# A change to a kernel

A Trainium2 kernel in raw Bass. Each change is traced through the code before it is run; then its result is given, and at the end why.

## The inputs

From the reference program:

~~~python
D_MODEL = 2048
BATCH = 1
SEQ = 256
DEPTH = 1
HEAD_DIM = 128
ATTN_WIDTH = 3 * D_MODEL // 4
N_ATTN_HEADS = ATTN_WIDTH // HEAD_DIM
ATTN_GROUPS = ((128, 1), (512, 4), (2048, 16))
N_GROUPS = len(ATTN_GROUPS)
HEADS_PER_GROUP = N_ATTN_HEADS // N_GROUPS
ATTN_OUT_WIDTH = HEADS_PER_GROUP * HEAD_DIM
BAND = 128
ROPE_THETA = 10000.0
POOL_WIDTH = D_MODEL // 4
POOL_WINDOWS = (2, 4, 8, 16)
POOL_GROUP = POOL_WIDTH // len(POOL_WINDOWS)
IN_WIDTH = 3 * ATTN_WIDTH + POOL_WIDTH + 2 * D_MODEL
PEER_HEADS = 8
PEER_QUERY_DIM = 256
PEER_HALF = PEER_QUERY_DIM // 2
PEER_N_KEYS = 128
PEER_N_EXPERTS = PEER_N_KEYS * PEER_N_KEYS
PEER_TOPK = 16
PEER_CHUNK = 128
EPS = 1e-6
CTX_LEN = 256
GRID_W = 64
DA_HEADS = 8
DA_HALF = HEAD_DIM // 2
MLA_HEADS = 8
MLA_NOPE = 128
MLA_ROPE = 64
MLA_V = 128
Q_RANK = 384
KV_RANK = 256
ROPE_DIM = 64
ROPE_BASE = 10000.0
D_FF = 5632
CONV_W = 3
N_MOD = 6
Q_BLOCK = 128
DA_WIDTH = DA_HEADS * HEAD_DIM
MLA_WIDTH = MLA_HEADS * MLA_V
def setup_inputs(seed=0):
    out = dict(first_inputs(seed))
    for name, value in second_inputs(seed + 1).items():
        if name != "x":
            out[name + "_2"] = value
    return out
def setup_inputs(seed=0):
    import zlib
    import numpy as np
    out = dict(_drawn_inputs(seed))
    spreads = {}
    factors = {'ada_b': 3.513,
     'norm1_g': 8.0,
     'pool_scale': 3.372,
     'norm2_g': 6.858,
     'final_g': 2.877,
     'norm1_w_2': 7.817,
     'q_norm_w_2': 8.0,
     'kv_norm_w_2': 8.0,
     'w_uq_2': 3.122,
     'lambda_q1_2': 4.538,
     'lambda_q2_2': 8.0,
     'lambda_k2_2': 8.0,
     'subln_w_2': 17.28,
     'norm2_w_2': 3.768,
     'conv_b_2': 8.0}
    for name, (base, spread) in spreads.items():
        noise = np.random.default_rng([zlib.crc32(name.encode()), seed]).standard_normal(out[name].shape)
        drawn = base * np.exp(spread * noise) if base else spread * noise
        out[name] = jnp.asarray(drawn.astype(out[name].dtype))
    for name, factor in factors.items():
        out[name] = (out[name] * factor).astype(out[name].dtype)
    return out
~~~

## The kernel

This version passes the check below. Parts that the changes do not touch are left out, as marked.

~~~python
from contextlib import ExitStack
import numpy as np
import concourse.bass as bass
from concourse import mybir
ALU = mybir.AluOpType
ACT = mybir.ActivationFunctionType
AX = mybir.AxisListType.X
F32 = mybir.dt.float32
F32R = mybir.dt.float32r
U32 = mybir.dt.uint32
P = 128
T = 256
D = 2048
KC = D // P
# ... lines 15 to 17 left out
HEADS = 12
# ... lines 19 to 27 left out
BLK = 16
NBLK = T // BLK
CTX = 256
TA = CTX + T
H2 = 8
SM_DA = 64 ** -0.5
SM_MLA = 192 ** -0.5
LAMBDA_INIT = 0.8 - 0.6
FF = 5632 // P
RING = 4
BANKS = 4
# ... lines 39 to 44 stand in the diff
for _name, _n in (("qk", 24), ("v", 12), ("gate", 36), ("branch", 8), ("wo", 16), ("wq", 16),
                  ("peer", 256), ("in2", 30), ("ukv", 2), ("uq", 4), ("wo2", 16), ("up", 88), ("down", 64)):
    TILES[_name] = _t
    _t += _n
OUTS = {}
# ... lines 50 to 53 left out
    OUTS[_name] = _t
    _t += _n
MIX_AFTER = 35
SPLIT, USED = {}, {}
_t = _n = 0
for _name, _tiles, _pieces, _outs in (("qk", 24, 4, 24), ("v", 12, 4, 12), ("peer", 256, 4, 256), ("q2", 8, 4, 8),
                                      ("k2", 8, 4, 8), ("v2", 8, 4, 8), ("c2", 6, 4, 6), ("up", 88, 4, 88),
                                      ("down", 64, 3, 16)):
    SPLIT[_name], USED[_name] = _t, _n
# ... lines 63 to 70 left out
N_CONST = _t
# ... lines 72 to 79 left out
N_VEC = _t
# ... lines 81 to 93 left out
        self.eng, self.sem, self.n, self.turn = eng, sem, 0, None
    def tick(self, ins):
        ins.then_inc(self.sem, 1)
        self.n += 1
# ... lines 98 to 103 left out
    def link(self, ins):
        self.tick(ins)
        self.sync()
# ... lines 107 to 110 left out
        base, _, per = self.turn
        assert self.n == per, (self.n, per)
        self.n, self.turn = base + per * turns, None
def build_program(nc, A, out):
    with ExitStack() as ctx:
        def sb(name, shape, dt=F32):
            return ctx.enter_context(nc.sbuf_tensor(name, shape, dt))
        def sem(name):
            return ctx.enter_context(nc.semaphore(name))
        hT = sb("hT", [P, KC, T])
        ring = sb("ring", [P, RING, D])
        const = sb("const", [P, N_CONST])
        vec = sb("vec", [P, N_VEC])
        mod1 = sb("mod1", [P, 96])
        mod2 = sb("mod2", [P, 96])
        modc = sb("modc", [P, 32])
        modt = sb("modt", [P, 16])
        coef = sb("coef", [P, KC])
        rs = sb("rs", [P, TA])
        small = sb("small", [P, 16])
        arena = sb("arena", [P, 105 * 256])
        ada = sb("ada", [P, 2, D])
        cb = sb("cb", [P, 2, D])
# ... lines 134 to 138 left out
        ps = ctx.enter_context(nc.psum_tensor("ps", [P, 8, 512], F32))
        gates_dram = nc.dram_tensor("gates_scratch", (NG, P, NBLK, 16 * BLK), F32, kind="Internal").ap()
        def room(kb, *shape, dt=F32):
            n = int(np.prod(shape))
            at = int(kb * 256)
            assert at + n <= 105 * 256, (kb, shape)
            v = arena[:, at:at + n]
            if dt is not F32:
                v = v.bitcast(dt)
            if len(shape) == 2:
                return v.rearrange("p (a b) -> p a b", a=shape[0])
            if len(shape) == 3:
                return v.rearrange("p (a b c) -> p a b c", a=shape[0], b=shape[1])
            return v
        def cst(name):
# ... lines 154 to 159 stand in the diff
        ga = room(52, KC, T)
# ... lines 161 to 165 left out
        rope_a = cbt[:, 0:512].rearrange("p (a b) -> p a b", a=2)
        rope_b = cbt[:, 512:1024].rearrange("p (a b) -> p a b", a=2)
        sc1 = cbt[:, 0:768].rearrange("p (a b) -> p a b", a=3)
        pt1 = cbt[:, 768:1536]
        mixw = cbt[:, 1536:2048].rearrange("p (a b) -> p a b", a=4)
        XL1, XH1 = split_room("x_low_1", 52, KC, T), split_room("x_high_1", 68, KC, T)
        W1 = split_room("w_parts_1", 84, PIECES, 2, PB * P)
        pq = room(16, KC, T)
        keys = room(32, KC, NKEY)
# ... lines 175 to 182 stand in the diff
        topf = room(90, KC, TOPK)
# ... lines 184 to 190 left out
        idT = room(96, 3, T)
# ... lines 192 to 200 left out
        X2L, X2H = split_room("x2_low", 81, KC, TA), split_room("x2_high", 49, KC, TA)
        W2 = split_room("w_parts_2", 113, PIECES, 2, PB * P)
        q2 = room(0, H2, T)
        k2 = room(8, H2, TA)
        v2 = room(24, 4, H2 * P)
        cq = room(40, 3, T)
        ckv = room(43, 2, TA)
        kr = room(47, TA)
# ... lines 209 to 211 left out
        kn = room(72, H2, TA)
# ... lines 213 to 220 stand in the diff
        WF = split_room("w_parts_ff", 76, PIECES, 2, PB * P)
        gp = [const[:, 264 * j:264 * j + T + 2] for j in range(2)]
# ... lines 223 to 241 left out
        w_slot = [sem(f"w_slot{j}") for j in range(RING)]
        acc_full = sem("acc_full")
        acc_free = sem("acc_free")
        a_slot = [sem(f"a_slot{j}") for j in range(2)]
        a_free = sem("a_free")
        x_in = sem("x_in")
        c_in = sem("c_in")
        const_in = sem("const_in")
        keys_in = sem("keys_in")
# ... lines 251 to 256 stand in the diff
        squared = sem("squared")
# ... lines 258 to 262 left out
        rotated = sem("rotated")
        roped = sem("roped")
        s_ready = sem("s_ready")
        max_ready = sem("max_ready")
        exp_ready = sem("exp_ready")
        p_ready = sem("p_ready")
        pt_ready = sem("pt_ready")
        pt_copied = sem("pt_copied")
        o_ready = sem("o_ready")
        o_copied = sem("o_copied")
# ... lines 273 to 281 left out
        oh_dve = sem("oh_dve")
        oh_pool = sem("oh_pool")
        g_full = sem("g_full")
        g_copied = sem("g_copied")
# ... lines 286 to 289 left out
        lam_exp = sem("lam_exp")
# ... lines 291 to 300 left out
        lo_ready = sem("lo_ready")
        piece_used = sem("piece_used")
# ... lines 303 to 307 left out
        def _(sp):
            def load(slot, src, made, n=D, split=None):
# ... lines 310 to 313 left out
                sp.dma_start(ring[:, slot % RING, 0:n], src).then_inc(w_slot[slot % RING], 16)
            def stream(name, src, count, n=D, o_name=None):
                o = OUTS[o_name or name]
# ... lines 317 to 327 stand in the diff
                for u in range(RING):
                    load(u, A["w_in"][i * RING + (RING + u)], None, split=i * (RING * PIECES) + (16 + PIECES * (u + 1)))
# ... lines 330 to 369 left out
            sp.wait_ge(out_done, 16)
        @block.gpsimd
        def _(pool_e):
# ... lines 373 to 402 stand in the diff
        def _(act):
            ch = Chain(act, act_done)
            def act_fn(*a, **k):
                return nc.scalar.activation(*a, **k)
# ... lines 407 to 423 left out
            def high(parts, stage_name, i, per, u, slot, n=PIECES * PB, at=0, pieces=PIECES):
                for j in range(pieces):
                    w = min(PB, n - PB * j) * P
                    used, full = at_free(stage_name, i, per, u, j)
                    if full is None:
                        act.wait_ge(piece_used, used)
                    else:
                        act.wait_ge(acc_full, full)
                    m = (pieces * u + j) % PIECES
                    act_fn(parts[:, m, 0, 0:w], ring[:, slot, j * PB * P:j * PB * P + w], ACT.Copy)\
                        .then_inc(hi_ready, 1)
# ... lines 435 to 443 left out
            with act.Fori(0, 24 // U) as i:
                for u in range(U):
                    tile_in("qk", i, U, u)
                    high(W1, "qk", i, U, u, u % RING)
# ... lines 448 to 464 stand in the diff
                o = OUTS["gate"] + k + (4 if k > MIX_AFTER else 0)
                act.wait_ge(acc_full, o + 1)
# ... lines 467 to 506 left out
            for tb in range(2):
                act.wait_ge(cand_ready, tb + 1)
                act_fn(ids[:, 2, :].rearrange("p (h k) -> p h k", h=EH), cv, ACT.Exp).then_inc(gate_exp, 1)
                act.wait_ge(ids_turned, tb + 1)
                act_fn(idT[:, :, tb * P:(tb + 1) * P], ps[:, 4, 0:3 * P].rearrange("p (a b) -> p a b", a=3),
                       ACT.Copy).then_inc(ids_copied, 1)
# ... lines 513 to 526 stand in the diff
            act_fn(cb[:, 0, :], cb[:, 0, :], ACT.Silu).then_inc(c_silu, 1)
            act_fn(cb[:, 1, :], cb[:, 1, :], ACT.Silu).then_inc(c_silu, 1)
# ... lines 529 to 548 left out
            def out_copy(o, to, n=T):
                act.wait_ge(acc_full, o + 1)
                src = ps[:, o % BANKS, 0:n]
                if len(to.shape) == 3:
                    src = src.rearrange("p (a b) -> p a b", a=to.shape[1])
                return act_fn(to, src, ACT.Copy)
# ... lines 555 to 564 stand in the diff
                        high(W2, name, i, 4, u, u)
                        if u:
                            take(i, u - 1)
# ... lines 568 to 574 stand in the diff
                    act.wait_ge(w_slot[tile % RING], 16 * (tile // RING + 1))
# ... lines 576 to 583 left out
            for n in range(16):
                to = kn[:, n, :] if n < 8 else vm[:, :, (n - 8) * P:(n - 7) * P]
                out_copy(OUTS["ukv"] + n, to, TA).then_inc(acc_free, 1)
# ... lines 587 to 618 stand in the diff
            act.wait_ge(sub_var, 1)
            act_fn(rs8, rs8, ACT.Sqrt).then_inc(sub_std, 1)
# ... lines 621 to 646 left out
        def _(pe):
            mm = nc.tensor.matmul
            ones, ident = cst("ones"), cst("ident")
            def bank(o):
                pe.wait_ge(acc_free, o + 1)
# ... lines 652 to 688 left out
            def split_tile(name, i, per, u, to, parts, high, low):
                for j in range(PIECES):
# ... lines 691 to 710 stand in the diff
            with pe.Fori(0, 24 // U) as i:
                for u in range(U):
                    pe.wait_ge(acc_free, i * U + (u + 1))
# ... lines 714 to 726 stand in the diff
                    pe.wait_ge(roped, 12)
# ... lines 728 to 800 left out
            for tb in range(2):
                pe.wait_ge(ids_ready, tb + 1)
                if tb:
                    pe.wait_ge(ids_copied, tb)
                for j in range(3):
                    ins = nc.tensor.transpose(ps[:, 4, j * P:(j + 1) * P], ids[:, j, :], ident)
# ... lines 807 to 818 stand in the diff
                for u in range(32):
                    pe.wait_ge(acc_free, i * 32 + (OUTS["peer"] + u + 1))
# ... lines 821 to 834 left out
            def loop_in2(name, turn):
                with pe.Fori(0, 2) as i:
                    for u in range(4):
                        pe.wait_ge(acc_free, i * 4 + (OUTS[name] + u + 1))
                        turn(i, u)
            loop_in2("q2", lambda i, u: split_tile("q2", i, 4, u, ps[:, u, 0:T], W2, lambda k: X2H[:, k, CTX:],
# ... lines 841 to 847 stand in the diff
                split_tile("c2", 0, 0, n, ps[:, o % BANKS, 0:TA - lo], W2, lambda k: X2H[:, k, lo:],
# ... lines 849 to 873 left out
            for n in range(13):
                if n >= 2:
                    pe.wait_ge(roped, 12 + n - 1)
                src, w = rope_step(n)
                mm(ps[:, 4 + n % 2, 0:w], cst("perm2"), src, start=True, stop=True).then_inc(rotated, 1)
            def s2(u):
# ... lines 880 to 903 stand in the diff
                pe.wait_ge(pt_copied, 8 + u + 1)
                if u >= 2:
# ... lines 906 to 918 stand in the diff
                    o2(s - 1)
# ... lines 920 to 951 left out
        def _(dve):
            ch = Chain(dve, dve_done)
            vv = nc.vector
            def ada_row(slot, wait, c_row, to):
                dve.wait_ge(a_slot[slot], wait)
# ... lines 957 to 963 stand in the diff
                dve.wait_ge(summed, i + 1)
# ... lines 965 to 974 left out
            dve.sem_inc(acc_free, BANKS)
            dve.sem_inc(lo_ready, 16)
# ... lines 977 to 984 stand in the diff
                for j in range(pieces):
                    w = min(PB, n - PB * j) * P
                    m = (pieces * u + j) % PIECES
                    dve.wait_ge(hi_ready, ready + j)
                    vv.tensor_tensor(parts[:, m, 1, 0:w], ring[:, slot, j * PB * P:j * PB * P + w],
                                     parts[:, m, 0, 0:w].bitcast(F32), ALU.subtract).then_inc(lo_ready, 1)
# ... lines 991 to 996 left out
            def shifted_lows(name, x, xh, xl, shift):
                for k in range(KC):
                    dve.wait_ge(shifted, before(name, "shifted") + k + 1)
                    vv.scalar_tensor_tensor(xl[:, k, :], x[:, k, :], shift[:, k:k + 1], xh[:, k, :].bitcast(F32),
# ... lines 1001 to 1008 stand in the diff
            norm("a1", hT, X, coef)
            lows(X, XH1, XL1, 0)
            with dve.Fori(0, 3) as i:
# ... lines 1012 to 1019 stand in the diff
                dve.wait_ge(rotated, rot_n + 1)
                ch.tick(vv.tensor_tensor(a, ps[:, bankn, 0:w].rearrange("p (a b) -> p a b", b=T), sin, ALU.mult))
                ch.link(vv.tensor_tensor(b, chunk, cos, ALU.mult))
                vv.tensor_tensor(chunk, a, b, ALU.add).then_inc(roped, 1)
                dve.wait_ge(roped, rot_n + 1)
# ... lines 1025 to 1035 stand in the diff
            ins.then_inc(zeroed, 1)
            def pool_rows():
                dve.wait_ge(acc_free, BANKS + OUTS["gate"] + 4)
# ... lines 1039 to 1054 left out
            for u in range(8):
# ... lines 1056 to 1074 left out
                for _ in range(3):
                    if at < 96:
# ... lines 1077 to 1083 stand in the diff
                for n in range(4):
# ... lines 1085 to 1122 left out
            for tb in range(2):
# ... lines 1124 to 1153 left out
                    .then_inc(ids_ready, 1)
# ... lines 1155 to 1166 stand in the diff
            def gated(i, u):
# ... lines 1168 to 1180 left out
            with dve.Fori(0, NG) as i:
                ch.enter(i, 39)
                for u in range(32):
# ... lines 1184 to 1188 left out
                    elif u > 16:
# ... lines 1190 to 1203 stand in the diff
                expert_out(i, 15)
                dve.wait_ge(acc_free, i * 32 + (BANKS + OUTS["peer"] + 32))
# ... lines 1206 to 1223 left out
            norm("q", cq, cq, vc("q_norm_w_2"))
# ... lines 1225 to 1236 stand in the diff
                m = w // T
                rope(n, 12 + n, 4 + n % 2, src, w, rope2[0][:, 0:m, :], rope2[1][:, 0:m, :],
# ... lines 1239 to 1259 stand in the diff
                                            ALU.mult, ALU.add).then_inc(p_ready, 1)
                else:
# ... lines 1262 to 1278 stand in the diff
            dve.sem_inc(h_ready, 1)
# ... lines 1280 to 1328 left out
            dve.sem_inc(h_ready, 1)
            norm("f2", hT, hT, vc("final_w_2"))
# ... lines 1331 to 1336 stand in the diff
def columns(v):
# ... lines 1338 to 1343 left out
    for qb, n in ((0, P), (1, T)):
# ... lines 1345 to 1364 left out
    low = p % 32 < 16
# ... lines 1366 to 1371 left out
def kernel(**inputs):
# ... lines 1373 to 1386 left out
    def wide(w, n):
# ... lines 1388 to 1394 stand in the diff
    uq_rope = np.concatenate([uq[:, :, P:], np.zeros((384, H2, 64), np.float32)], axis=2)
# ... lines 1396 to 1399 left out
    arrays = {
# ... lines 1401 to 1405 left out
        "const": constants(),
# ... lines 1407 to 1420 stand in the diff
        "w_up_2": tiled(up),
# ... lines 1422 to 1425 left out
    A = {k: nc.dram_tensor(f"in_{k}", v.shape, F32, kind="ExternalInput").ap() for k, v in arrays.items()}
# ... lines 1427 to 1430 left out
~~~

## The check

Each version is built for the chip and then run in the instruction-level simulator with its race detector on. The run must end, and the outputs must be finite and agree with the reference within bounds. A version can fail by a data race, a semaphore race, a deadlock, NaN or inf, wrong values, a read of memory that it has not written, or a refusal by the build. The simulator fills memory that was never written with NaN and refuses most reads of bytes that still belong to an earlier tile.

## Change 1, to the kernel above

~~~diff
--- before.py
+++ after.py
@@ -39,6 +39,7 @@
 U = 8
 PIECES = 4
 PB = 4
+OHT, OHB = 4, 4
 TWO = 2
 TILES = {}
 _t = 0
@@ -154,6 +155,7 @@
             return const[:, CONST[name][0]:CONST[name][1]]
         def vc(name):
             return vec[:, VEC[name][0]:VEC[name][1]]
+        ada0 = [room(16 + 8 * j, D) for j in range(8)]
         X = room(0, KC, T)
         qk = room(16, 24, T)
         v1 = room(40, 2, HEADS * P)
@@ -175,8 +177,8 @@
         score = [room(40, KC, NKEY), room(48, KC, NKEY)]
         cand = cb[:, 0, :].rearrange("p (h i) -> p h i", h=EH)
         eq = cb[:, 1, :].rearrange("p (h k j) -> p h k j", h=EH, k=TOPK)
-        oh1 = [room(56 + 8 * j, 8, P) for j in range(2)]
-        oh2 = [room(60 + 8 * j, 8, P) for j in range(2)]
+        oh1 = [room(56 + 4 * j, OHT, P) for j in range(OHB)]
+        oh2 = [room(58 + 4 * j, OHT, P) for j in range(OHB)]
         stage = [room(72 + 8 * j, P, BLK) for j in range(2)]
         topv = room(88, KC, TOPK)
         topi = room(89, KC, TOPK, dt=U32)
@@ -213,8 +215,8 @@
         qm = room(88, 2 * H2, T)
         mix = cb[:, :, :].rearrange("p a (b c) -> p (a b) c", c=T)
         adaf = ada[:, :, :].rearrange("p a b -> p (a b)")
-        prob = [adaf[:, 1024 * j:1024 * j + 1024].rearrange("p (a b) -> p a b", a=2) for j in range(2)]
-        wt2 = [adaf[:, 2048 + 512 * j:2560 + 512 * j] for j in range(2)]
+        prob = [adaf[:, 1024 * j:1024 * j + 1024].rearrange("p (a b) -> p a b", a=2) for j in range(3)]
+        wt2 = [adaf[:, 3072 + 512 * j:3584 + 512 * j] for j in range(2)]
         rs8 = room(0, H2, T)
         sq8 = room(8, H2, T)
         HH, HL = split_room("hidden_high", 32, FF, T), split_room("hidden_low", 92, FF, T)
@@ -251,6 +253,8 @@
         c2_in = sem("c2_in")
         ctx_in = sem("ctx_in")
         c_silu = sem("c_silu")
+        a0_slot = [sem(f"a0_slot{j}") for j in range(8)]
+        a0_used = sem("a0_used")
         zeroed = sem("zeroed")
         dve_done = sem("dve_done")
         act_done = sem("act_done")
@@ -317,11 +321,17 @@
                 with sp.Fori(0, count // U) as i:
                     for u in range(U):
                         load(u, src[i * U + u], i * U + (o + u + 1 - RING), n)
-            sp.dma_start(hT[:], A["x"]).then_inc(x_in, 16)
             sp.dma_start(cb[:, 0, :], A["c"]).then_inc(c_in, 16)
-            sp.dma_start(const[:], A["const"]).then_inc(const_in, 16)
-            sp.dma_start(vec[:], A["vec"]).then_inc(const_in, 16)
-            sp.dma_start(mixw, A["pool_mix"]).then_inc(const_in, 16)
+            for t in range(32):
+                if t >= 8:
+                    sp.wait_ge(a0_used, t - 7)
+                sp.dma_start(ada0[t % 8], A["ada"][t]).then_inc(a0_slot[t % 8], 16)
+                if t == 8:
+                    sp.dma_start(hT[:], A["x"]).then_inc(x_in, 16)
+                if t == 16:
+                    sp.dma_start(const[:], A["const"]).then_inc(const_in, 16)
+                    sp.dma_start(vec[:], A["vec"]).then_inc(const_in, 16)
+                    sp.dma_start(mixw, A["pool_mix"]).then_inc(const_in, 16)
             for u in range(RING):
                 load(u, A["w_in"][u], None)
             with sp.Fori(0, 36 // RING) as i:
@@ -373,30 +383,31 @@
             def ada_load(tile, slot, src):
                 pool_e.wait_ge(a_free, tile + 1)
                 pool_e.dma_start(ada[:, slot, :], src).then_inc(a_slot[slot], 16)
-            with pool_e.Fori(0, 48) as i:
+            pool_e.wait_ge(a0_used, 24)
+            with pool_e.Fori(0, 32) as i:
                 for u in range(2):
-                    ada_load(i * 2 + u, u, A["ada"][i * 2 + u])
+                    ada_load(i * 2 + u, u, A["ada"][i * 2 + (32 + u)])
             pool_e.wait_ge(o_ready, 8)
             pool_e.dma_start(keys, A["keys"]).then_inc(keys_in, 16)
             with pool_e.Fori(0, NBLK) as i:
-                for j in range(2):
-                    pool_e.wait_ge(oh_dve, i * 2 + (j + 1))
-                    tok = bass.ds(i * 16 + 8 * j, 8)
+                for j in range(OHB):
+                    pool_e.wait_ge(oh_dve, i * OHB + (j + 1))
+                    tok = bass.ds(i * 16 + OHT * j, OHT)
                     nc.gpsimd.tensor_tensor(
-                        oh2[j], oh2[j], idT[:, 2, tok].unsqueeze(2).broadcast_to([P, 8, P]), ALU.mult,
+                        oh2[j], oh2[j], idT[:, 2, tok].unsqueeze(2).broadcast_to([P, OHT, P]), ALU.mult,
                     ).then_inc(oh_pool, 1)
             pool_e.wait_ge(ids_ready, 2)
             pool_e.dma_start(cb[:, 0, :], A["c_2"]).then_inc(c2_in, 16)
             pool_e.dma_start(cb[:, 1, :], A["c_ctx_2"]).then_inc(c2_in, 16)
-            pool_e.wait_ge(g_full, TWO + 2 * NBLK)
-            pool_e.wait_ge(g_copied, TWO + 2 * NBLK)
+            pool_e.wait_ge(g_full, OHB + OHB * NBLK)
+            pool_e.wait_ge(g_copied, OHB + OHB * NBLK)
             pool_e.wait_ge(g_stored[0], 16 + 16 * NBLK // 2)
             pool_e.wait_ge(g_stored[1], 16 + 16 * NBLK // 2)
             with pool_e.Fori(0, NG) as i:
                 pool_e.wait_ge(at_ready, i * 16 + TWO)
                 pool_e.dma_start(G, gates_dram[i]).then_inc(g_in, 16)
                 for u in range(12):
-                    ada_load(i * 12 + (96 + u), u % 2, A["ada"][i * 12 + (96 + u)])
+                    ada_load(i * 12 + (64 + u), u % 2, A["ada"][i * 12 + (96 + u)])
             pool_e.wait_ge(h_ready, 2)
             pool_e.dma_start(ctxT, A["ctx"]).then_inc(ctx_in, 16)
         @block.scalar
@@ -448,17 +459,17 @@
                     if u:
                         qk_out(i, u - 1)
                 qk_out(i, U - 1)
-            def v_out(n):
-                o = OUTS["v"] + n
+            def v_out(m):
+                o = OUTS["v"] + 2 * m + 1
                 act.wait_ge(acc_full, o + 1)
-                act_fn(v1[:, :, n * P:(n + 1) * P], ps[:, o % BANKS, 0:T].rearrange("p (a b) -> p a b", a=2),
-                       ACT.Copy).then_inc(acc_free, 1)
+                act_fn(v1[:, :, m * T:(m + 1) * T], ps[:, o % BANKS, :].rearrange("p (a b) -> p a b", a=2),
+                       ACT.Copy).then_inc(acc_free, 2)
             for n in range(HEADS):
                 tile_in("v", 0, 0, n)
                 high(W1, "v", 0, 0, n, n % RING)
-                if n:
-                    v_out(n - 1)
-            v_out(HEADS - 1)
+                if n % 2 == 0 and n:
+                    v_out(n // 2 - 1)
+            v_out(HEADS // 2 - 1)
             act.wait_ge(zeroed, 1)
             act.wait_ge(const_in, 48)
             for k in range(36):
@@ -513,14 +524,11 @@
             with act.Fori(0, NBLK // 2) as i:
                 for j in range(2):
                     act.wait_ge(g_stored[j], i * 16 + 16)
-                    for hv in range(2):
-                        act.wait_ge(g_full, i * 4 + (TWO + 2 * j + hv + 1))
-                        for q in range(2):
-                            t0 = 8 * hv + 4 * q
-                            ins = act_fn(stage[j][:, :, t0:t0 + 4],
-                                         ps[:, 4 + 2 * hv + q, :].rearrange("p (t c) -> p c t", t=4), ACT.Copy)
-                        ins.then_inc(g_copied, 1)
-                    act.wait_ge(g_copied, i * 4 + (TWO + 2 * j + 2))
+                    for q in range(OHB):
+                        act.wait_ge(g_full, i * (2 * OHB) + (OHB + OHB * j + q + 1))
+                        act_fn(stage[j][:, :, OHT * q:OHT * q + OHT],
+                               ps[:, 4 + q, :].rearrange("p (t c) -> p c t", t=OHT), ACT.Copy).then_inc(g_copied, 1)
+                    act.wait_ge(g_copied, i * (2 * OHB) + (OHB + OHB * (j + 1)))
                     act.dma_start(gates_dram[:, :, i * 2 + j, :].rearrange("g p f -> p g f"),
                                   stage[j].rearrange("p (g c) t -> p g (c t)", g=NG)).then_inc(g_stored[j], 16)
             act.wait_ge(c2_in, 32)
@@ -555,10 +563,7 @@
             def out_loop(name, skip, to, n):
                 def take(i, u):
                     act.wait_ge(acc_full, i * 4 + (OUTS[name] + u + 1))
-                    place, src = to(i, u), ps[:, u % BANKS, 0:n]
-                    if name == "v2":
-                        src = src.rearrange("p (a b) -> p a b", a=4)
-                    act_fn(place, src, ACT.Copy).then_inc(acc_free, 1)
+                    act_fn(to(i, u), ps[:, u % BANKS, 0:n], ACT.Copy).then_inc(acc_free, 1)
                 with act.Fori(0, 2) as i:
                     for u in range(4):
                         act.wait_ge(w_slot[u], i * 16 + 16 * ((TILES["in2"] + skip + u) // RING + 1))
@@ -568,7 +573,18 @@
                     take(i, 3)
             out_loop("q2", 0, lambda i, u: q2[:, i * 4 + u, :], T)
             out_loop("k2", 8, lambda i, u: k2[:, i * 4 + u, :], TA)
-            out_loop("v2", 16, lambda i, u: v2[:, :, bass.ds(i * 512 + u * P, P)], TA)
+            def v2_out(i, m):
+                act.wait_ge(acc_full, i * 4 + (OUTS["v2"] + 2 * m + 2))
+                act_fn(v2[:, :, bass.ds(i * 512 + m * T, T)],
+                       ps[:, 2 * m:2 * m + 2, :].rearrange("p a (b c) -> p (a b) c", c=T), ACT.Copy)\
+                    .then_inc(acc_free, 2)
+            with act.Fori(0, 2) as i:
+                for u in range(4):
+                    act.wait_ge(w_slot[u], i * 16 + 16 * ((TILES["in2"] + 16 + u) // RING + 1))
+                    high(W2, "v2", i, 4, u, u)
+                    if u == 2:
+                        v2_out(i, 0)
+                v2_out(i, 1)
             for n in range(7):
                 if n < 6:
                     tile = TILES["in2"] + 24 + n
@@ -587,32 +603,34 @@
             for n in range(16):
                 out_copy(OUTS["uq"] + n, qm[:, n, :], T).then_inc(acc_free, 1)
             act.wait_ge(max_ready, 8 + 1)
-            act_fn(small[:, 8:10], small[:, 8:10], ACT.Exp).then_inc(lam_exp, 1)
+            act_fn(small[:, 12:14], small[:, 12:14], ACT.Exp).then_inc(lam_exp, 1)
             def stage_exp(u):
                 two = u < 16
                 act.wait_ge(max_ready, 8 + 1 + u + 1)
                 for j in range(2 if two else 1):
-                    ins = act_fn(prob[u % 2][:, j, :], ps[:, 2 * (u % 2) + j, :], ACT.Exp,
-                                 bias=small[:, 4 * (u % 2) + j:4 * (u % 2) + j + 1],
-                                 scale=SM_DA if two else SM_MLA,
-                                 accum_out=small[:, 4 * (u % 2) + 2 + j:4 * (u % 2) + 3 + j])
+                    c = 4 * (u % 3) + j
+                    ins = act_fn(prob[u % 3][:, j, :], ps[:, 2 * (u % 3) + j, :], ACT.Exp,
+                                 bias=small[:, c:c + 1], scale=SM_DA if two else SM_MLA,
+                                 accum_out=small[:, c + 2:c + 3])
                 ins.then_inc(exp_ready, 1)
             def stage_turn(u):
                 act.wait_ge(pt_ready, 8 + u + 1)
                 if u >= 2:
                     act.wait_ge(o_ready, 8 + u - 1)
-                act_fn(wt2[u % 2], ps[:, 4 + u % 2, :], ACT.Copy).then_inc(pt_copied, 1)
+                act_fn(wt2[u % 2], ps[:, 6, :], ACT.Copy).then_inc(pt_copied, 1)
             def stage_out(u):
                 head, qb = u // 2, u % 2
                 act.wait_ge(o_ready, 8 + u + 1)
-                act_fn(mix[:, head, qb * P:(qb + 1) * P], ps[:, 6 + u % 2, 0:P], ACT.Copy).then_inc(o_copied, 1)
-            for s in range(32 + 2):
+                act_fn(mix[:, head, qb * P:(qb + 1) * P], ps[:, 7, (u % 2) * P:(u % 2 + 1) * P], ACT.Copy)\
+                    .then_inc(o_copied, 1)
+            stage_exp(0)
+            for s in range(32 + 1):
+                if s + 1 < 32:
+                    stage_exp(s + 1)
                 if s < 32:
-                    stage_exp(s)
-                if 1 <= s <= 32:
-                    stage_turn(s - 1)
-                if s >= 2:
-                    stage_out(s - 2)
+                    stage_turn(s)
+                if s >= 1:
+                    stage_out(s - 1)
             act.wait_ge(o_copied, 8 + 16)
             for b in range(2):
                 act_fn(sq8[:, 4 * b:4 * b + 4, :], mix[:, 4 * b:4 * b + 4, :], ACT.Square).then_inc(sub_sq, 1)
@@ -691,20 +709,22 @@
                     ins = piece(to, parts, j, i * (per * PIECES) + (16 + SPLIT[name] + PIECES * u + j + 1),
                                 PB * j, PB, high, low, KC)
                     ins.then_inc(piece_used if j < PIECES - 1 else acc_full, 1)
-            def split_tokens_first(name, i, per, u, bank_n, parts, high, low, tbs):
-                for j in range(PIECES):
-                    pe.wait_ge(lo_ready, i * (per * PIECES) + (16 + SPLIT[name] + PIECES * u + j + 1))
-                    for tb in range(tbs):
-                        to, tok = ps[:, bank_n, tb * P:(tb + 1) * P], slice(tb * P, (tb + 1) * P)
-                        for b in range(PB):
-                            k = PB * j + b
-                            w_high, w_low = (parts[:, j, h, b * P:(b + 1) * P] for h in range(2))
-                            first = k == 0
-                            mm(to, high[:, k, tok], w_high, start=first and tb == 0, stop=False, skip_group_check=True)
-                            mm(to, low[:, k, tok], w_high, start=False, stop=False, skip_group_check=True)
-                            ins = mm(to, high[:, k, tok], w_low, start=False, stop=(k == KC - 1),
-                                     skip_group_check=True)
-                    ins.then_inc(piece_used if j < PIECES - 1 else acc_full, 1)
+            def split_values(name, i, per, m, bank_of, parts, high, low, tbs):
+                for t in range(2):
+                    u = 2 * m + t
+                    for j in range(PIECES):
+                        pe.wait_ge(lo_ready, i * (per * PIECES) + (16 + SPLIT[name] + PIECES * u + j + 1))
+                        for tb in range(tbs):
+                            to, tok = bank_of(tb), slice(tb * P, (tb + 1) * P)
+                            for b in range(2):
+                                k = 8 * t + 2 * j + b
+                                w_high, w_low = (parts[:, j, h, b * 2 * P:(b + 1) * 2 * P] for h in range(2))
+                                mm(to, high[:, k, tok], w_high, start=(k == 0 and tb % 2 == 0), stop=False,
+                                   skip_group_check=True)
+                                mm(to, low[:, k, tok], w_high, start=False, stop=False, skip_group_check=True)
+                                ins = mm(to, high[:, k, tok], w_low, start=False, stop=(k == KC - 1),
+                                         skip_group_check=True)
+                        ins.then_inc(piece_used if j < PIECES - 1 else acc_full, 1)
             pe.wait_ge(const_in, 48)
             norm_sum("a1", X, KC)
             pe.wait_ge(xl_ready, 4)
@@ -714,13 +734,15 @@
                     split_tile("qk", i, U, u, ps[:, u % BANKS, 0:T], W1, lambda k: XH1[:, k, :],
                                lambda k: XL1[:, k, :])
             pe.wait_ge(acc_free, BANKS + OUTS["v"])
-            for n in range(HEADS):
-                bank(OUTS["v"] + n)
-                split_tokens_first("v", 0, 0, n, (OUTS["v"] + n) % BANKS, W1, XH1, XL1, 2)
-                if n >= 2:
-                    pe.wait_ge(roped, n - 1)
-                mm(ps[:, 4 + n % 2, :], cst("perm1"), qk[:, 2 * n:2 * n + 2, :], start=True, stop=True)\
-                    .then_inc(rotated, 1)
+            for m in range(HEADS // 2):
+                bank(OUTS["v"] + 2 * m + 1)
+                split_values("v", 0, 0, m, lambda tb: ps[:, (OUTS["v"] + 2 * m + 1) % BANKS, tb * T:(tb + 1) * T],
+                             W1, XH1, XL1, 2)
+                for n in (2 * m, 2 * m + 1):
+                    if n >= 2:
+                        pe.wait_ge(roped, n - 1)
+                    mm(ps[:, 4 + n % 2, :], cst("perm1"), qk[:, 2 * n:2 * n + 2, :], start=True, stop=True)\
+                        .then_inc(rotated, 1)
             def s1(u):
                 hs, qb = u // 2, u % 2
                 if u == 0:
@@ -807,12 +829,12 @@
                 ins.then_inc(ids_turned, 1)
             pe.wait_ge(ids_copied, 2)
             with pe.Fori(0, NBLK) as i:
-                for j in range(2):
-                    pe.wait_ge(oh_pool, i * 2 + (j + 1))
-                    pe.wait_ge(g_copied, i * 2 + (j - 1 + TWO))
-                    for q in range(8):
-                        ins = mm(ps[:, 4 + 2 * j + q // 4, (q % 4) * P:(q % 4 + 1) * P], oh1[j][:, q, :],
-                                 oh2[j][:, q, :], start=True, stop=True)
+                for j in range(OHB):
+                    pe.wait_ge(oh_pool, i * OHB + (j + 1))
+                    pe.wait_ge(g_copied, i * OHB + (j + 1))
+                    for q in range(OHT):
+                        ins = mm(ps[:, 4 + j, q * P:(q + 1) * P], oh1[j][:, q, :], oh2[j][:, q, :],
+                                 start=True, stop=True)
                     ins.then_inc(g_full, 1)
             pe.wait_ge(xl_ready, 8)
             with pe.Fori(0, NG) as i:
@@ -841,7 +863,11 @@
                                                    lambda k: X2L[:, k, CTX:]))
             loop_in2("k2", lambda i, u: split_tile("k2", i, 4, u, ps[:, u, :], W2, lambda k: X2H[:, k, :],
                                                    lambda k: X2L[:, k, :]))
-            loop_in2("v2", lambda i, u: split_tokens_first("v2", i, 4, u, u, W2, X2H, X2L, 4))
+            with pe.Fori(0, 2) as i:
+                for m in range(2):
+                    pe.wait_ge(acc_free, i * 4 + (OUTS["v2"] + 2 * m + 2))
+                    split_values("v2", i, 4, m, lambda tb: ps[:, 2 * m + tb // 2, (tb % 2) * T:(tb % 2 + 1) * T],
+                                 W2, X2H, X2L, 4)
             for n in range(6):
                 o, lo = OUTS["c2"] + n, 0 if n < 3 else CTX
                 bank(o)
@@ -880,24 +906,24 @@
                 h, qb = (u // 2) % 8, u % 2
                 if u == 0:
                     pe.wait_ge(roped, 12 + 13)
-                if u >= 2:
-                    pe.wait_ge(exp_ready, 8 + u - 1)
+                if u >= 3:
+                    pe.wait_ge(exp_ready, 8 + u - 2)
                 cols = slice(qb * P, (qb + 1) * P)
                 if u < 16:
                     for j in range(2):
                         rows = slice(64 * j, 64 * j + 64)
-                        ins = mm(ps[:, 2 * (u % 2) + j, :], q2[rows, h, cols], k2[rows, h, :], start=True, stop=True)
+                        ins = mm(ps[:, 2 * (u % 3) + j, :], q2[rows, h, cols], k2[rows, h, :], start=True, stop=True)
                 else:
-                    mm(ps[:, 2 * (u % 2), :], qm[:, h, cols], kn[:, h, :], start=True, stop=False)
-                    ins = mm(ps[:, 2 * (u % 2), :], qm[:, 8 + h, cols], kr, start=False, stop=True)
+                    mm(ps[:, 2 * (u % 3), :], qm[:, h, cols], kn[:, h, :], start=True, stop=False)
+                    ins = mm(ps[:, 2 * (u % 3), :], qm[:, 8 + h, cols], kr, start=False, stop=True)
                 ins.then_inc(s_ready, 1)
             def t2(u):
                 pe.wait_ge(p_ready, 8 + u + 1)
-                if u >= 2:
-                    pe.wait_ge(pt_copied, 8 + u - 1)
+                if u:
+                    pe.wait_ge(pt_copied, 8 + u)
                 for kb in range(4):
-                    ins = nc.tensor.transpose(ps[:, 4 + u % 2, kb * P:(kb + 1) * P],
-                                              prob[u % 2][:, 0, kb * P:(kb + 1) * P], ident)
+                    ins = nc.tensor.transpose(ps[:, 6, kb * P:(kb + 1) * P],
+                                              prob[u % 3][:, 0, kb * P:(kb + 1) * P], ident)
                 ins.then_inc(pt_ready, 1)
             def o2(u):
                 h = (u // 2) % 8
@@ -906,13 +932,14 @@
                     pe.wait_ge(o_copied, 8 + u - 1)
                 vv = v2 if u < 16 else vm
                 for kb in range(4):
-                    ins = mm(ps[:, 6 + u % 2, 0:P], vv[:, kb, h * P:(h + 1) * P], wt2[u % 2][:, kb * P:(kb + 1) * P],
+                    ins = mm(ps[:, 7, (u % 2) * P:(u % 2 + 1) * P], vv[:, kb, h * P:(h + 1) * P], wt2[u % 2][:, kb * P:(kb + 1) * P],
                              start=(kb == 0), stop=(kb == 3))
                 ins.then_inc(o_ready, 1)
             s2(0)
+            s2(1)
             for s in range(32 + 1):
-                if s + 1 < 32:
-                    s2(s + 1)
+                if s + 2 < 32:
+                    s2(s + 2)
                 if s < 32:
                     t2(s)
                 if s >= 1:
@@ -957,7 +984,7 @@
                 vv.tensor_tensor_reduce(ada[:, slot, :], ada[:, slot, :], c_row, 1.0, 0.0, ALU.mult, ALU.add,
                                         to).then_inc(a_free, 1)
             def ada_static(tile, to):
-                ada_row(tile % 2, 16 * (tile // 2 + 1), cb[:, 0, :], to)
+                ada_row(tile % 2, 16 * ((tile - 32) // 2 + 1), cb[:, 0, :], to)
             def norm(name, src, dst, gain, shift_cols=None, cols=T):
                 i = NORM_AT[name]
                 _, n, _, width, _ = NORMS[i]
@@ -977,8 +1004,8 @@
             dve.sem_inc(piece_used, PIECES - 1)
             dve.sem_inc(a_free, TWO)
             dve.sem_inc(at_ready, TWO)
-            dve.sem_inc(g_copied, TWO)
-            dve.sem_inc(g_full, TWO)
+            dve.sem_inc(g_copied, OHB)
+            dve.sem_inc(g_full, OHB)
             for j in range(2):
                 dve.sem_inc(g_stored[j], 16)
             def low(parts, ready, u, slot, n=PIECES * PB, pieces=PIECES):
@@ -1001,8 +1028,10 @@
                                             ALU.add, ALU.subtract).then_inc(xl_ready, 1)
             dve.wait_ge(c_silu, 1)
             for t in range(32):
-                ada_static(t, mod1[:, t:t + 1])
-            dve.wait_ge(a_free, 2 + 32)
+                dve.wait_ge(a0_slot[t % 8], 16 * (t // 8 + 1))
+                vv.tensor_tensor_reduce(ada0[t % 8], ada0[t % 8], cb[:, 0, :], 1.0, 0.0, ALU.mult, ALU.add,
+                                        mod1[:, t:t + 1]).then_inc(a0_used, 1)
+            dve.wait_ge(a0_used, 32)
             dve.wait_ge(const_in, 48)
             ch.link(vv.tensor_tensor(mod1[:, 0:32], mod1[:, 0:32], vc("ada_b")[:, 0:32], ALU.add))
             gain_of(mod1[:, 16:32], vc("norm1_g"))
@@ -1012,8 +1041,8 @@
                 ch.enter(i, 1)
                 for u in range(8):
                     low(W1, i * (U * PIECES) + (SPLIT["qk"] + PIECES * u + 1), u, u % RING)
-                    ada_row(u % 2, i * 64 + 16 * ((32 + u) // 2 + 1), cb[:, 0, :], modt[:, u:u + 1])
-                dve.wait_ge(a_free, i * 8 + (2 + 32 + 8))
+                    ada_row(u % 2, i * 64 + 16 * (u // 2 + 1), cb[:, 0, :], modt[:, u:u + 1])
+                dve.wait_ge(a_free, i * 8 + (2 + 8))
                 ch.link(vv.tensor_copy(mod1[:, bass.ds(i * 8 + 32, 8)], modt[:, 0:8]))
             ch.leave(3)
             def rope(step, rot_n, bankn, chunk, w, a, b, cos, sin):
@@ -1025,11 +1054,14 @@
             def both(name, n):
                 return cst(name).unsqueeze(1).broadcast_to([P, n, T])
             at = 56
-            for n in range(HEADS):
-                low(W1, SPLIT["v"] + PIECES * n + 1, n, n % RING)
-                ada_static(at, mod1[:, at:at + 1])
-                at += 1
-                rope(n, n, 4 + n % 2, qk[:, 2 * n:2 * n + 2, :], 512, rope_a, rope_b, both("cos1", 2), both("sin1", 2))
+            for m in range(HEADS // 2):
+                for n in (2 * m, 2 * m + 1):
+                    low(W1, SPLIT["v"] + PIECES * n + 1, n, n % RING)
+                    ada_static(at, mod1[:, at:at + 1])
+                    at += 1
+                for n in (2 * m, 2 * m + 1):
+                    rope(n, n, 4 + n % 2, qk[:, 2 * n:2 * n + 2, :], 512, rope_a, rope_b, both("cos1", 2),
+                         both("sin1", 2))
             dve.wait_ge(acc_full, OUTS["gate"])
             for j in range(3):
                 ins = vv.memset(pads[j], 0.0)
@@ -1077,7 +1109,7 @@
                         ada_static(at, mod1[:, at:at + 1])
                         at += 1
             assert at == 96, at
-            dve.wait_ge(a_free, 2 + 96)
+            dve.wait_ge(a_free, 2 + 64)
             ch.link(vv.tensor_tensor(mod1[:, 32:96], mod1[:, 32:96], vc("ada_b")[:, 32:96], ALU.add))
             for t in range(8):
                 g = ga if t % 2 == 0 else gb
@@ -1155,12 +1187,12 @@
                 dve.wait_ge(ids_ready, tb + 1)
             dve.wait_ge(ids_copied, 2)
             with dve.Fori(0, NBLK) as i:
-                for j in range(2):
-                    tok = bass.ds(i * 16 + 8 * j, 8)
-                    dve.wait_ge(g_full, i * 2 + (j + TWO - 1))
-                    many = iota.unsqueeze(1).broadcast_to([P, 8, P])
-                    vv.tensor_tensor(oh1[j], many, idT[:, 0, tok].unsqueeze(2).broadcast_to([P, 8, P]), ALU.is_equal)
-                    vv.tensor_tensor(oh2[j], many, idT[:, 1, tok].unsqueeze(2).broadcast_to([P, 8, P]), ALU.is_equal)\
+                for j in range(OHB):
+                    tok = bass.ds(i * 16 + OHT * j, OHT)
+                    dve.wait_ge(g_full, i * OHB + (j + 1))
+                    many = iota.unsqueeze(1).broadcast_to([P, OHT, P])
+                    vv.tensor_tensor(oh2[j], many, idT[:, 1, tok].unsqueeze(2).broadcast_to([P, OHT, P]), ALU.is_equal)
+                    vv.tensor_tensor(oh1[j], many, idT[:, 0, tok].unsqueeze(2).broadcast_to([P, OHT, P]), ALU.is_equal)\
                         .then_inc(oh_dve, 1)
             lows(X, XH, XL, 4)
             dve.wait_ge(c_silu, 3)
@@ -1190,14 +1222,14 @@
                         expert_out(i, u - 17)
                     m, slot = u // 2, (u // 2) % 2
                     if m < 4 and u % 2 == 0:
-                        dve.wait_ge(a_slot[slot], i * 96 + 16 * ((96 + m) // 2 + 1))
+                        dve.wait_ge(a_slot[slot], i * 96 + 16 * ((64 + m) // 2 + 1))
                         ch.link(vv.tensor_tensor_reduce(junk, ada[:, slot, :], cb[:, 1, :], 1.0, 0.0, ALU.mult,
                                                         ALU.add, modt[:, 12 + m:13 + m]))
                     if m < 12 and u % 2:
-                        dve.wait_ge(a_slot[slot], i * 96 + 16 * ((96 + m) // 2 + 1))
+                        dve.wait_ge(a_slot[slot], i * 96 + 16 * ((64 + m) // 2 + 1))
                         vv.tensor_tensor_reduce(ada[:, slot, :], ada[:, slot, :], cb[:, 0, :], 1.0, 0.0, ALU.mult,
                                                 ALU.add, modt[:, m:m + 1]).then_inc(a_free, 1)
-                dve.wait_ge(a_free, i * 12 + (2 + 96 + 12))
+                dve.wait_ge(a_free, i * 12 + (2 + 64 + 12))
                 ch.tick(vv.tensor_copy(mod2[:, bass.ds(i * 4, 4)], modt[:, 0:4]))
                 ch.tick(vv.tensor_copy(mod2[:, bass.ds(i * 8 + 32, 8)], modt[:, 4:12]))
                 ch.link(vv.tensor_copy(modc[:, bass.ds(i * 4, 4)], modt[:, 12:16]))
@@ -1225,12 +1257,12 @@
             for j in range(2):
                 ch.tick(vv.tensor_tensor_reduce(vc(f"lambda_q{j + 1}_2"), vc(f"lambda_q{j + 1}_2"),
                                                 vc(f"lambda_k{j + 1}_2"), 1.0, 0.0, ALU.mult, ALU.add,
-                                                small[:, 8 + j:9 + j]))
+                                                small[:, 12 + j:13 + j]))
             ch.sync()
             dve.sem_inc(max_ready, 1)
             dve.wait_ge(lam_exp, 1)
-            ch.link(vv.tensor_tensor(small[:, 10:11], small[:, 9:10], small[:, 8:9], ALU.subtract))
-            ch.link(vv.tensor_scalar(small[:, 10:11], small[:, 10:11], -LAMBDA_INIT, None, ALU.add))
+            ch.link(vv.tensor_tensor(small[:, 14:15], small[:, 13:14], small[:, 12:13], ALU.subtract))
+            ch.link(vv.tensor_scalar(small[:, 14:15], small[:, 14:15], -LAMBDA_INIT, None, ALU.add))
             dve.wait_ge(acc_free, BANKS + OUTS["wo2"])
             for n in range(13):
                 src, w = rope_step(n)
@@ -1239,21 +1271,21 @@
                      both("cos2", m), both("sin2", m))
             def max2(u):
                 two = 2 if u < 16 else 1
-                b = 2 * (u % 2)
+                b = 2 * (u % 3)
                 dve.wait_ge(s_ready, 8 + u + 1)
-                if u >= 2:
-                    dve.wait_ge(p_ready, 8 + u - 1)
-                m = small[:, 4 * (u % 2):4 * (u % 2) + two]
+                if u >= 3:
+                    dve.wait_ge(p_ready, 8 + u - 2)
+                m = small[:, 4 * (u % 3):4 * (u % 3) + two]
                 ch.link(vv.tensor_reduce(m, ps[:, b:b + two, :], AX, ALU.max))
                 vv.tensor_scalar(m, m, -(SM_DA if two == 2 else SM_MLA), None, ALU.mult).then_inc(max_ready, 1)
             def prob2(u):
                 two = 2 if u < 16 else 1
-                s0 = 4 * (u % 2) + 2
+                s0 = 4 * (u % 3) + 2
                 dve.wait_ge(exp_ready, 8 + u + 1)
                 ch.link(vv.reciprocal(small[:, s0:s0 + two], small[:, s0:s0 + two]))
-                w = prob[u % 2]
+                w = prob[u % 3]
                 if two == 2:
-                    ch.tick(vv.tensor_scalar(w[:, 1, :], w[:, 1, :], small[:, s0 + 1:s0 + 2], small[:, 10:11],
+                    ch.tick(vv.tensor_scalar(w[:, 1, :], w[:, 1, :], small[:, s0 + 1:s0 + 2], small[:, 14:15],
                                              ALU.mult, ALU.mult))
                     ch.sync()
                     vv.scalar_tensor_tensor(w[:, 0, :], w[:, 0, :], small[:, s0:s0 + 1], w[:, 1, :],
@@ -1262,17 +1294,18 @@
                     vv.tensor_scalar(w[:, 0, :], w[:, 0, :], small[:, s0:s0 + 1], None, ALU.mult)\
                         .then_inc(p_ready, 1)
             max2(0)
+            max2(1)
             for s in range(32):
-                if s + 1 < 32:
-                    max2(s + 1)
                 prob2(s)
+                if s + 2 < 32:
+                    max2(s + 2)
             dve.wait_ge(sub_sum, 1)
             vv.tensor_scalar(rs8.rearrange("p a b -> p (a b)"), ps[:, 0:4, :].rearrange("p a b -> p (a b)"),
                              1.0 / P, EPS, ALU.mult, ALU.add).then_inc(sub_var, 1)
             dve.wait_ge(sub_std, 1)
             ch.link(vv.reciprocal(rs8, rs8))
-            ch.link(vv.tensor_scalar(small[:, 11:12], vc("subln_w_2"), 1.0 - LAMBDA_INIT, None, ALU.mult))
-            vv.scalar_tensor_tensor(mix[:, 0:H2, :], mix[:, 0:H2, :], small[:, 11:12], rs8, ALU.mult, ALU.mult)\
+            ch.link(vv.tensor_scalar(small[:, 15:16], vc("subln_w_2"), 1.0 - LAMBDA_INIT, None, ALU.mult))
+            vv.scalar_tensor_tensor(mix[:, 0:H2, :], mix[:, 0:H2, :], small[:, 15:16], rs8, ALU.mult, ALU.mult)\
                 .then_inc(mixed, 1)
             residual("wo2", 2, mod2, 32)
             dve.wait_ge(acc_free, BANKS + OUTS["up"])
@@ -1331,6 +1364,9 @@
 def tiled(w):
     k, n = w.shape
     return w.reshape(k // P, P, n // P, P).transpose(2, 1, 0, 3).reshape(n // P, P, k)
+def tiled_values(w):
+    k, n = w.shape
+    return w.reshape(2, KC // 2, P, n // (2 * P), 2 * P).transpose(3, 0, 2, 1, 4).reshape(n // P, P, k)
 def chunks(x):
     n, f = x.shape
     return x.reshape(n, f // P, P).transpose(2, 1, 0)
@@ -1388,7 +1424,7 @@
         t = tiled(w)
         return t.reshape(t.shape[0] // n, n, P, t.shape[2]).transpose(0, 2, 1, 3).reshape(-1, P, n * t.shape[2])
     wa, wp = wide(a["w_attn_branch"][0], 4), wide(a["w_pool_branch"][0], 4)
-    w2 = a["w_in_2"][0]
+    w1, w2 = a["w_in"][0], a["w_in_2"][0]
     zeros = np.zeros((D, 64), np.float32)
     w2 = np.concatenate([w2[:, :3072], w2[:, 3456:3712], w2[:, 3712:], zeros, w2[:, 3072:3456]], axis=1)
     uq = a["w_uq_2"][0].reshape(384, H2, 192)
@@ -1407,14 +1443,14 @@
         "vec": np.concatenate(vectors, axis=1),
         "pool_mix": a["pool_mix"][0].transpose(1, 0, 2),
         "ada": np.concatenate([rows1, rows2[order]], axis=0),
-        "w_in": tiled(a["w_in"][0]),
+        "w_in": np.concatenate([tiled(w1[:, :3072]), tiled_values(w1[:, 3072:4608]), tiled(w1[:, 4608:])], axis=0),
         "w_branch": np.stack([wa, wp], axis=1).reshape(8, P, D),
         "w_out": tiled(a["w_out"][0]),
         "peer_wq": tiled(a["peer_wq"][0]),
         "keys": a["peer_keys"][0].transpose(3, 0, 1, 2).reshape(P, KC, NKEY),
         "peer_down": a["peer_down"][0].reshape(NKEY, NKEY, KC, P).transpose(1, 3, 2, 0).reshape(NKEY, P, D),
         "peer_up": a["peer_up"][0].reshape(NKEY, NG, 16, KC, P).transpose(1, 3, 0, 2, 4).reshape(NKEY, P, D),
-        "w_in_2": tiled(w2),
+        "w_in_2": np.concatenate([tiled(w2[:, :2048]), tiled_values(w2[:, 2048:3072]), tiled(w2[:, 3072:])], axis=0),
         "w_ukv_2": wide(ukv, 8),
         "w_uq_2": wide(uq, 4),
         "w_o_2": tiled(a["w_o_2"][0]),
~~~

### Trace

1. Hunks in order.
- `OHT, OHB = 4, 4`: new constants.
- `ada0`: eight rooms over arena 16..80.
- `oh1`/`oh2`: four buffers of 4 tokens.
- `prob` gets three slots; `wt2` moves to 3072.
- Semaphores `a0_slot[8]` and `a0_used`.
- SP: 32 ada tiles go through `ada0`; x loads at t=8, const/vec/mixw at t=16.
- Pool: 64 static ada tiles, four one-hot scalings per block, new g waits, ada index base 64.
- ACT: `v_out` in pairs, gate copies per bank, `v2_out` in pairs, lambda at `small[12:14]`, three score slots, turn bank 6, output bank 7 in halves.
- PE: `split_values`, a one-hot loop over banks 4..7, v/v2 loops, new `s2`/`t2`/`o2` banks and new `s2`/`t2` waits.
- DVE: ada waits, paired v loop, one-hots, `max2`/`prob2`, columns 12..15.
- Host: `tiled_values`.

2. Does `ada0` overlap anything live? Each room is 2048 floats, 8 units, so the last ends at 80. X is 0..16, W1 84..100, XL1 52..68 and XH1 68..84. The split parts come after the norm, which DVE reaches only past `dve.wait_ge(a0_used, 32)`. `cbt`, which holds `mixw`, is defined in a left-out line, so its place is not shown.
Tile t=8 waits `a0_used` 1, meaning tile 0 was used; t=31 waits 24, tile 23. DVE waits `a0_slot[t % 8]` at 16 for t=0 and 64 for t=31. Only one DMA is in flight per slot semaphore, so each wait means its own tile landed.

3. Can the later x and const loads cause a cycle? The x load needs `a0_used` 1, which needs `c_silu` 1 from ACT. ACT's order of Silu and squares is left out. DVE's printed order has no x or const wait before the 32 reductions. No cycle is visible.

4. Ada counts. Pool loads tiles 0..63 from rows 32..95. DVE in trip i waits `i*64+16*(u//2+1)`: trip 0 u=7 gives 64, and trip 2 u=7 gives 192, the 12th load of that slot. Tile 56 waits 16*13=208 and tile 95 waits 512, the 32nd load. `a_free` reaches 2+64. The NG loop waits 16*33 for m=0 and 96 more per trip, matching six loads per slot.

5. One-hot ring. `g_full` and `g_copied` start at 4. In trip 0, DVE j=3 waits `g_full` 4: met. In trip 1, j=0 waits 5, so matmul group 0 is done and `oh1[0]` is free. PE in trip 1 j=0 waits `g_copied` 5, so bank 4 was copied. The last wait is 15*4+4=64. ACT waits `i*8+(4+4*j+q+1)`: 5 first, 68 last. Pool's final waits are 4+64=68, which match.
The DVE increment now sits on the `oh1` write while Pool reads `oh2`. The `oh2` write is the earlier instruction on the same strict FIFO, so the later one's completion covers it. Sizes: 512 floats each, 2 units, 56..72 in total as before.

6. Value layout. `tiled_values` gives tile 2m+t, partition, then 8 k-chunks of 256 columns. PE reads piece j, half b at `b*2*P`, with `k = 8*t + 2*j + b`: t=0 j=0 b=0 gives 0, and t=1 j=3 b=1 gives 15. Output is 128 tokens by 256 columns. `start` is true only at k=0 on an even tb; the odd tb then finds clear bits in the same bank and overwrites, as the Trainium skill's PSUM page states for later groups on disjoint columns.

7. v banks and counts. OUTS v is 24, so the banks are 1,3,1,3. m=2 waits `acc_free` 30, which is 26 outputs freed, pair 0 included. ACT frees by 2 after `acc_full` 26, 28 and so on. Is there a cycle? `high(5)` needs tile 4, which needs `v_out(0)`, issued after `high(2)`: fine. DVE runs low 0,1 then rope 0,1; PE runs tiles 0,1 then rotations 0,1. Rotation 2 waits `roped` 1, already coming. The last pair, in bank 3, is guarded for gate output 39, which needs 36 freed.

8. v2. Banks 2m and 2m+1 are used; PE waits `acc_free` for OUTS+2m+2, so both are freed. `v2_out` views two banks as four blocks of 256, in tb order. Advanced Engine Details allows one instruction to read several PSUM banks. The c2 stage's first bank 0 is covered by the pair's +2.

9. Second attention, score side. `s2(3)` reuses banks 0,1 after `exp_ready` 9, which is exp(0). Banks 4,5 are first used by `s2(2)`, after `roped` 25. `max2(3)` waits `p_ready` 9, prob2(0). Does exp(3) overwrite `prob[0]` before t2(0) reads it? ACT issues exp(3) at s=2, after stage_turn(1) waited for `pt_ready` 10, so t2(0) is done. `small` slots cover 0..11, lambda uses 12..14 and the scaled `subln_w_2` uses 15. `prob` plus `wt2` is 3072+1024=4096 floats, exactly `ada`.

10. Turn bank 6. `t2(u)` waits `pt_copied` 8+u, so turn(u-1) has been copied. `wt2[u % 2]` waits `o_ready` 8+u-1, so o2(u-2) is done. Both hold.

11. Output bank 7. PE writes `ps[:, 7, (u % 2) * P:...]` after `pt_copied` 8+u+1 and, for u>=2, `o_copied` 8+u-1. Take u=5: it needs turn(5) and out(3). ACT at s=5 runs exp(6), turn(5), out(4). out(4) reads bank 7 columns 0:128; o2(5) writes bank 7 columns 128:256. Is out(4) ordered before o2(5)? PE at s=6 runs s2(8), needing exp(5); t2(6), needing prob2(6), exp(6) and turn(5); then o2(5). Each of these ACT events comes before out(4), so none orders it. `o_copied` 12 means only out(3).
At u=1 there is no `o_copied` wait at all, and out(0) stands after turn(1) in the same way. At u=31 it is out(30) against o2(31). Before the change the banks were 6 and 7 by parity, so the distance of two was enough.

12. Do disjoint columns save it? The PSUM page says to guard by bank × quadrant, not address: a TensorE write and a ScalarE read of disjoint columns in one bank raise `PSUM_COLLISION`. Both accesses cover all 128 partitions. o2's `start` clears only bits, and o2(4) was already complete, so the values themselves are not disturbed apart from a collision.

13. Weighing. The ada ring, one-hots, value layout and score slots close on their waits. Bank 7 stays open: ACT's read of output u-1 and PE's write of output u share a bank with no edge between them in every trip from u=1. Four transposes lie between them on PE, so an actual overlap in time is not certain, but the missing order is. The forecast is a PSUM bank conflict on bank 7; the doubt is whether the detector judges by bank or only by bytes.

Verdict before the run: it fails with a data race (chance of passing: 32 in 100).

### Result

The version failed with a data race.

~~~text
PsumBankConflict: PSUM bank conflict (core 0): PE WRITE(ps) and the earlier Activation READ(ps) both use PSUM bank 7, partitions 0-31, and nothing orders them: the earlier instruction is Activation instruction #1790 and engine PE is only synchronized with Activation instructions through #1789.
Prior Instruction I-3195 : ACT Activation wait:S[o_ready]>=9 out=[dt.float32@cb_set:[[4096, 128], [1, 128]]] in=[dt.float32@ps_set+3584:[[4096, 128], [1, 128]], 0, 1, 0] func=ActivationFunctionType.Copy  update:S[o_copied]++1
Current Instruction I-10139 :  PE Matmult wait:S[pt_copied]>=10 out=[dt.float32@ps_set+3712:[[4096, 128], [1, 128]]] in=[dt.float32@ada_set+3584:[[4096, 128], [1, 128]], dt.float32@arena_set+6144:[[26880, 128], [1, 128]]] start_tensor_calc=True stop_tensor_calc=False tile_size=(128, 128) tile_position=(0, 0) 
~~~

## Trying a fix

Step 11 found this fault, and 12 the bank rule. PE's matmul at `ps` 3712 is the start of `o2(1)`, waiting `pt_copied` 10; Activation #1790, reading 3584 after `o_ready` 9, is `stage_out(0)`, and #1789 fits `stage_turn(1)`. `o2(u)` must wait for `stage_out(u - 1)`, from u=1.

~~~diff
--- before.py
+++ after.py
@@ -929,6 +929,6 @@
                 h = (u // 2) % 8
                 pe.wait_ge(pt_copied, 8 + u + 1)
-                if u >= 2:
-                    pe.wait_ge(o_copied, 8 + u - 1)
+                if u:
+                    pe.wait_ge(o_copied, 8 + u)
                 vv = v2 if u < 16 else vm
                 for kb in range(4):
~~~

`o_copied` 8+u means that `stage_out(u - 1)` has finished reading bank 7 before `o2(u)` writes it. No cycle arises: ACT issues that copy right after `stage_turn(u)`, which `o2(u)` already awaits, and the copy needs only `o2(u - 1)`, earlier on PE. The last wait is 39 of 40. Scores in banks 0 to 5 and turns in bank 6 have full waits. What remains is a fault later in the program that the early stop hid. Chance of passing: 85 in 100.

The patched version passed the check.

The run confirms that waiting for copy u-1 ends the bank 7 conflict and that the rest of the changed program passes this check; the patched version was not run on a chip. The patch cures the fault. It gives up the overlap between ACT's copy of one output and PE's matmuls for the next, while the column halves, the three score slots and the rest of the change stay. No other printed place needs the mend. The count 39 of 40 takes 8 increments of `o_copied` from the first attention, whose lines are left out; only the offset 8 in the printed waits shows them.

## Why change 1 failed

The rule is on the Trainium skill's PSUM page: guard by bank and quadrant, not by address. That page measured a TensorE write against ScalarE reads, disjoint columns included, as `PSUM_COLLISION` with wrong reads, so a chip would be harmed whenever the two overlap. Before the change, `ps[:, 6 + u % 2, 0:P]` gave neighbouring outputs separate banks, which made a wait two steps back sufficient.

The trace in hindsight. Steps 11 and 12 decided it: the copy u-1 has no edge to `o2(u)`, and disjoint columns of one bank do not help.

Step 13 is false where it says "Four transposes lie between them on PE" of every trip. At s=32 neither `s2` nor `t2` is issued, so `o2(31)` directly follows `o2(30)`, whose completion releases `stage_out(30)`; no transposes separate them.

The result settles step 13's doubt whether the detector judges by bank or by bytes: by bank. The pass of the patched version agrees with step 13 that the other rings close on their waits. Step 2 admits that the place of `cbt` is not printed, and step 3 that ACT's early order is not. Step 7 rests on the unprinted `OUTS` table and `at_free` without saying so.

To carry over. When outputs that alternated between two PSUM banks are packed into column halves of one bank, recheck the reuse wait: where both halves lie on the same partitions, PE's write must be ordered after the other engine's copy of the immediately preceding output, not only after the one two steps back, unless that copy itself waits until both halves are written, as `v_out` does.
